# A change to a kernel

A Trainium2 kernel in Tile. Each change is traced through the code before it is run; then its result is given, and at the end why.

## The inputs

From the reference program:

~~~python
D_MODEL = 2048
BATCH = 1
SEQ = 256
DEPTH = 1
D_CONV = D_MODEL // 2
CONV_GROUPS = 16
CONV_WIDTH = 3
D_ATTN = D_MODEL - D_CONV
N_HEADS = 8
HEAD_DIM = D_ATTN // N_HEADS
D_MIX = D_CONV + D_ATTN
D_IN = 4 * D_CONV + 4 * D_ATTN
MOBA_BLOCK = 256
MOBA_TOPK = 3
Q_CHUNK = 64
EPS = 1e-6
kernel_name = "hymba_conv_moba_hybrid"
_drawn_inputs = setup_inputs
def setup_inputs(seed: int = 0) -> dict:
    key = jax.random.key(seed)
    ks = jax.random.split(key, 9)
    x = jax.random.normal(ks[0], (BATCH, SEQ, D_MODEL), jnp.float32)
    norm_gain = 1.0 + 0.1 * jax.random.normal(ks[1], (DEPTH, D_MODEL), jnp.float32)
    w_in = jax.random.normal(ks[2], (DEPTH, D_MODEL, D_IN), jnp.float32) * D_MODEL ** -0.5
    conv_w = jax.random.normal(ks[3], (DEPTH, CONV_WIDTH, D_CONV), jnp.float32) * CONV_WIDTH ** -0.5
    q_norm_gain = 1.0 + 0.1 * jax.random.normal(ks[4], (DEPTH, HEAD_DIM), jnp.float32)
    k_norm_gain = 1.0 + 0.1 * jax.random.normal(ks[5], (DEPTH, HEAD_DIM), jnp.float32)
    conv_out_gain = 1.0 + 0.1 * jax.random.normal(ks[6], (DEPTH, D_CONV), jnp.float32)
    attn_out_gain = 1.0 + 0.1 * jax.random.normal(ks[7], (DEPTH, D_ATTN), jnp.float32)
    w_out = jax.random.normal(ks[8], (DEPTH, D_MIX, D_MODEL), jnp.float32) * D_MIX ** -0.5
    return {"x": x, "norm_gain": norm_gain, "w_in": w_in, "conv_w": conv_w,
            "q_norm_gain": q_norm_gain, "k_norm_gain": k_norm_gain,
            "conv_out_gain": conv_out_gain, "attn_out_gain": attn_out_gain, "w_out": w_out}
def setup_inputs(seed=0):
    import zlib
    import numpy as np
    out = dict(_drawn_inputs(seed))
    spreads = {}
    factors = {}
    for name, (base, spread) in spreads.items():
        noise = np.random.default_rng([zlib.crc32(name.encode()), seed]).standard_normal(out[name].shape)
        drawn = base * np.exp(spread * noise) if base else spread * noise
        out[name] = __import__('jax').numpy.asarray(drawn.astype(out[name].dtype))
    for name, factor in factors.items():
        out[name] = (out[name] * factor).astype(out[name].dtype)
    return out
~~~

## The kernel

This version passes the check below.

~~~python
from contextlib import ExitStack
import numpy as np
import concourse.bass as bass
import concourse.tile as tile
from concourse import mybir
from concourse._compat import with_exitstack
from concourse.masks import make_identity
F32 = mybir.dt.float32
FR = mybir.dt.float32r
BF16 = mybir.dt.bfloat16
AF = mybir.ActivationFunctionType
OP = mybir.AluOpType
AX = mybir.AxisListType
P = 128
SEQ = 256
NT = SEQ // P
DM = 2048
KT = DM // P
DG = 1024
CW = 512
HD = 128
NH = DG // HD
HPC = CW // HD
PK = 2
EPS = 1e-6
MASKED = -3.0e38
ORDER = (("q", 0, 8), ("k", 0, 10), ("v", 0, 12), ("q", 1, 9), ("k", 1, 11), ("v", 1, 13),
         ("za", 0, 14), ("za", 1, 15),
         ("h", 0, 0), ("c", 0, 4), ("b", 0, 2), ("z", 0, 6),
         ("h", 1, 1), ("c", 1, 5), ("b", 1, 3), ("z", 1, 7))
G_IN, G_Q, G_K, G_C, G_A = 0, 16, 17, 18, 26
NPAR = 34
LEAD = 3
NWARM = 8
@with_exitstack
def hybrid_layer(ctx: ExitStack, tc: tile.TileContext, xT, x, w_in, w_out, par, conv_w, out):
    nc = tc.nc
    cst = ctx.enter_context(tc.tile_pool(name="cst", bufs=1))
    wp = ctx.enter_context(tc.tile_pool(name="wp", bufs=LEAD + 2))
    tp = ctx.enter_context(tc.tile_pool(name="tp", bufs=1))
    ps = ctx.enter_context(tc.tile_pool(name="ps", bufs=4, space=bass.MemoryType.PSUM))
    ctx.enter_context(tc.manual_schedule())
    def t2k(shape=(P, CW)):
        return tp.tile(list(shape), F32, name="t2k", bufs=14)
    def aux():
        return ps.tile([P, CW], F32, name="aux")
    prm = cst.tile([P, NPAR], F32, name="prm")
    warm = cst.tile([P, CW], BF16, name="warm")
    nc.vector.memset(warm, 0.0)
    a = aux()
    for i in range(NWARM):
        nc.tensor.matmul(a, warm[:, :P], warm, start=i == 0, stop=i == NWARM - 1)
    spark = cst.tile([P, 1], F32, name="spark")
    nc.scalar.activation(spark, warm[:, :1], AF.Copy)
    neg_half = cst.tile([P, NT * HPC], F32, name="neg_half")
    nc.gpsimd.memset(neg_half, -0.5)
    ident = cst.tile([P, P], F32, name="ident")
    make_identity(nc, ident)
    msk = cst.tile([P, 3, P], F32, name="msk")
    nc.gpsimd.memset(msk, 0.0)
    for b in (0, 2):
        nc.gpsimd.affine_select(out=msk[:, b], in_=msk[:, b], compare_op=OP.is_ge, fill=MASKED, base=0,
                                pattern=[[-1, P]], channel_multiplier=1)
    todo = {}
    def at(slot, f, *args):
        todo.setdefault(slot, []).append((f, args))
    def rsqrt_mean(dst, ssq, n, count):
        ms = tp.tile([P, NT * HPC], F32, name="ms", bufs=4)
        nc.vector.tensor_scalar(ms[:, :n], ssq, 1.0 / count, EPS, op0=OP.mult, op1=OP.add)
        nc.gpsimd.tensor_tensor(dst, ms[:, :n], neg_half[:, :n], op=OP.pow)
    def sum_squares(dst, src):
        junk = tp.tile([P, CW], BF16, name="junk", bufs=2)
        nc.scalar.activation(junk, src, AF.Square, accum_out=dst)
    xh = cst.tile([P, KT, SEQ], FR, name="xh")
    xl = cst.tile([P, KT, SEQ], FR, name="xl")
    x_raw = {}
    def load_xT(k, n):
        if k % PK == 0:
            x_raw[k // PK] = t2k((P, PK, SEQ))
        nc.sync.dma_start(x_raw[k // PK][:, k % PK:k % PK + n], xT[:, k:k + n])
        if k == 0:
            nc.sync.dma_start(prm, par)
    def split_x(k):
        src, g = x_raw[k // PK][:, k % PK], prm[:, G_IN + k:G_IN + k + 1]
        nc.scalar.activation(xh[:, k], src, AF.Copy, scale=g)
        nc.vector.scalar_tensor_tensor(xl[:, k], src, g, xh[:, k].bitcast(F32), op0=OP.mult, op1=OP.subtract)
    rx = cst.tile([P, NT], F32, name="rx")
    ssq_x = cst.tile([P, NT, DM // CW], F32, name="ssq_x")
    def load_x(n, t):
        r = t2k()
        nc.sync.dma_start(r, x[t * P:(t + 1) * P, n * CW:(n + 1) * CW])
        return r
    def x_squares(n, t, r):
        sum_squares(ssq_x[:, t, n:n + 1], r)
    def group_rms(r, ssq, n):
        tot = tp.tile([P, NT], F32, name="tot", bufs=2)
        nc.vector.tensor_reduce(tot, ssq, axis=AX.X, op=OP.add)
        rsqrt_mean(r, tot, NT, n)
    qkT, v_sb, o_sb, sq, ssq_h, r_h, qn = {}, {}, {}, {}, {}, {}, {}
    den = cst.tile([P, NT, NH], F32, name="den")
    rden = cst.tile([P, NT, NH], F32, name="rden")
    scale = HD ** -0.5
    def head_squares(key, t, acc):
        sq[key, t] = tp.tile([P, HPC, HD], F32, name="sq", bufs=2)
        nc.scalar.activation(sq[key, t], acc, AF.Square)
    def head_rms(key):
        ssq_h[key] = tp.tile([P, NT, HPC], F32, name="ssq", bufs=2)
        for t in range(NT):
            nc.vector.tensor_reduce(ssq_h[key][:, t], sq.pop((key, t)), axis=AX.X, op=OP.add)
            nc.vector.tensor_scalar(ssq_h[key][:, t], ssq_h[key][:, t], rx[:, t:t + 1], rx[:, t:t + 1],
                                    op0=OP.mult, op1=OP.mult)
        r_h[key] = tp.tile([P, NT, HPC], F32, name="r", bufs=2)
        rsqrt_mean(r_h[key].rearrange("p t h -> p (t h)"), ssq_h[key].rearrange("p t h -> p (t h)"), NT * HPC, HD)
    def head_norm(key, t, acc):
        f = tp.tile([P, HPC], F32, name="f", bufs=2)
        nc.vector.tensor_scalar(f, r_h[key][:, t], rx[:, t:t + 1], None, op0=OP.mult)
        qn[key, t] = t2k((P, HPC, HD))
        nc.vector.tensor_mul(qn[key, t], acc.rearrange("p (h d) -> p h d", h=HPC),
                             f[:, :, None].to_broadcast([P, HPC, HD]))
    def head_transposes(key, t, col):
        a = aux()
        for i in range(HPC):
            nc.tensor.transpose(a[:, i * P:(i + 1) * P], qn[key, t][:, i], ident)
        if t == 0:
            qkT[key] = tp.tile([P, HPC, SEQ], F32, name="qkT", bufs=4)
        return a
    def head_transposed(key, t, col, a):
        nc.scalar.activation(qkT[key][:, :, t * P:(t + 1) * P], a.rearrange("d (h t) -> d h t", h=HPC), AF.Copy,
                             scale=prm[:, col:col + 1])
    def then(slot, f, g, *args):
        r = f(*args)
        at(slot, g, *args, r)
    sc, mx, pr, pT = {}, {}, {}, {}
    def scores(h):
        c, i = divmod(h, HPC)
        q, k = qkT["q", c], qkT["k", c]
        a = sc[h] = aux()
        nc.tensor.matmul(a[:, :P], q[:, i, :P], k[:, i, :P], start=True, stop=True)
        nc.tensor.matmul(a[:, P:3 * P], q[:, i, P:], k[:, i, :], start=True, stop=True)
    parts = ((0, slice(0, P)), (1, slice(P, 3 * P)))
    def mask(h):
        s = pr[h] = tp.tile([P, 3 * P], F32, name="s", bufs=3)
        mx[h] = tp.tile([P, NT], F32, name="mx", bufs=2)
        m = msk.rearrange("p b k -> p (b k)")
        for t, sl in parts:
            nc.vector.tensor_tensor_reduce(out=s[:, sl], in0=sc[h][:, sl], in1=m[:, sl], scale=-scale, scalar=3.0e38,
                                           op0=OP.add, op1=OP.min, accum_out=mx[h][:, t:t + 1])
    def exponent(h):
        p = tp.tile([P, 3 * P], F32, name="p", bufs=3)
        for t, sl in parts:
            nc.scalar.activation(p[:, sl], pr[h][:, sl], AF.Exp, scale=-1.0, bias=mx[h][:, t:t + 1],
                                 accum_out=den[:, t, h:h + 1])
        pr[h] = p
    def p_transposes(h):
        nc.vector.reciprocal(rden[:, :, h], den[:, :, h])
        a = pT[h] = aux()
        for b in range(3):
            nc.tensor.transpose(a[:, b * P:(b + 1) * P], pr[h][:, b * P:(b + 1) * P], ident)
    def p_transposed(h):
        a, pT[h] = pT[h], tp.tile([P, 3 * P], F32, name="pT", bufs=2)
        nc.scalar.activation(pT[h], a[:, :3 * P], AF.Copy)
    def attend(h):
        c, i = divmod(h, HPC)
        a = sc[h] = aux()
        v0, v1 = (v_sb[c, t][:, i * HD:(i + 1) * HD] for t in range(NT))
        nc.tensor.matmul(a[:, :HD], pT[h][:, :P], v0, start=True, stop=True)
        nc.tensor.matmul(a[:, HD:2 * HD], pT[h][:, P:2 * P], v0, start=True, stop=False)
        nc.tensor.matmul(a[:, HD:2 * HD], pT[h][:, 2 * P:], v1, start=False, stop=True)
    def attended(h):
        c, i = divmod(h, HPC)
        if i == 0:
            for t in range(NT):
                o_sb[c, t] = t2k((P, HPC, HD))
        for t in range(NT):
            nc.scalar.activation(o_sb[c, t][:, i], sc[h][:, t * HD:(t + 1) * HD], AF.Copy, scale=rden[:, t, h:h + 1])
    yh = cst.tile([P, KT, SEQ], FR, name="yh")
    yl = cst.tile([P, KT, SEQ], FR, name="yl")
    ssq_a = cst.tile([P, NT, 2], F32, name="ssq_a")
    ssq_c = cst.tile([P, NT, 2], F32, name="ssq_c")
    r_a = cst.tile([P, NT], F32, name="r_a")
    r_c = cst.tile([P, NT], F32, name="r_c")
    ys = {}
    def y_gate(key, r, t, o, z):
        y = ys[key, t] = t2k()
        nc.vector.scalar_tensor_tensor(y, o, r[:, t:t + 1], z, op0=OP.mult, op1=OP.mult)
    def y_transposes(key, b, kt, col):
        a = aux()
        for j in range(2):
            for t in range(NT):
                nc.tensor.transpose(a[:, (j * NT + t) * P:(j * NT + t + 1) * P],
                                    ys[key, t][:, (b + j) * P:(b + j + 1) * P], ident)
        return a
    def y_transposed(key, b, kt, col, a):
        for j in range(2):
            src, g = a[:, j * SEQ:(j + 1) * SEQ], prm[:, col + j:col + j + 1]
            nc.scalar.activation(yh[:, kt + j], src, AF.Copy, scale=g)
            nc.vector.scalar_tensor_tensor(yl[:, kt + j], src, g, yh[:, kt + j].bitcast(F32),
                                           op0=OP.mult, op1=OP.subtract)
    def y_out(slot, key, kt, col):
        for b in (0, 2):
            at(slot + b // 2, then, slot + b // 2 + 1, y_transposes, y_transposed, key, b, kt + b, col + b)
    def flat(o):
        return o.rearrange("p h d -> p (h d)")
    h_sb, u_sb, cv, yc, z_sb, cw, sh = {}, {}, {}, {}, {}, {}, {}
    def conv_weights(c):
        cw[c] = tp.tile([P, 3, CW], F32, name="cw", bufs=1)
        nc.gpsimd.dma_start(cw[c], conv_w[:, c * CW:(c + 1) * CW].partition_broadcast(P))
    def shift(c):
        for s in (1, 2):
            for t in range(NT):
                sh[c, s, t] = t2k()
            nc.vector.memset(sh[c, s, 0][:s], 0.0)
            nc.gpsimd.dma_start(sh[c, s, 1][:s], u_sb[c, 0][P - s:])
            for t in range(NT):
                nc.gpsimd.dma_start(sh[c, s, t][s:112 + s], u_sb[c, t][:112])
                nc.gpsimd.dma_start(sh[c, s, t][112 + s:], u_sb[c, t][112:P - s])
    def conv_now(c, t):
        cv[c, t] = t2k()
        nc.vector.tensor_mul(cv[c, t], u_sb[c, t], cw[c][:, 2])
    def conv_tap(c, t, s):
        nc.vector.tensor_mul(sh[c, s, t], sh[c, s, t], cw[c][:, 2 - s])
        nc.vector.tensor_add(cv[c, t], cv[c, t], sh[c, s, t])
    def scaled(dst, key, c, t, acc, func, tag="t2k"):
        d = dst[key] = t2k() if tag == "t2k" else tp.tile([P, CW], F32, name=tag, bufs=4)
        nc.scalar.activation(d, acc, func, scale=rx[:, t:t + 1])
    def gated(dst, c, t, acc, other):
        d = dst[c, t] = t2k()
        nc.vector.scalar_tensor_tensor(d, acc, rx[:, t:t + 1], other[c, t], op0=OP.mult, op1=OP.mult)
    def finish(name, c, accs, e):
        T = range(NT)
        if name in ("q", "k"):
            key, col = (name, c), G_Q if name == "q" else G_K
            for t in T:
                at(e + 1, head_squares, key, t, accs[t])
                at(e + 4 + t, head_norm, key, t, accs[t])
                at(e + 6 + t, then, e + 7 + t, head_transposes, head_transposed, key, t, col)
            at(e + 2, head_rms, key)
        elif name == "v":
            for t in T:
                at(e + 1, scaled, v_sb, (c, t), c, t, accs[t], AF.Copy, "v")
            for i in range(HPC):
                h, b = c * HPC + i, e + 2 + 2 * i
                for d, f in enumerate((scores, mask, exponent, p_transposes, p_transposed, attend, attended)):
                    at(b + d, f, h)
        elif name == "h":
            for t in T:
                at(e + 1, scaled, h_sb, (c, t), c, t, accs[t], AF.Copy)
        elif name == "za":
            for t in T:
                at(e + 1, scaled, z_sb, ("a", c, t), c, t, accs[t], AF.Silu)
        elif name == "z":
            for t in T:
                at(e + 1, scaled, z_sb, ("c", c, t), c, t, accs[t], AF.Silu)
                at(e + 2, lambda c=c, t=t: y_gate(("c", c), r_c, t, yc[c, t], z_sb["c", c, t])) if c else None
        elif name == "c":
            for t in T:
                at(e + 1, gated, u_sb, c, t, accs[t], h_sb)
                at(e + 2, conv_now, c, t)
                for s in (1, 2):
                    at(e + 3 + 2 * t + s, conv_tap, c, t, s)
            at(e + 2, shift, c)
        elif name == "b":
            for t in T:
                at(e + 1, gated, yc, c, t, accs[t], cv)
                at(e + 2, lambda c=c, t=t: sum_squares(ssq_c[:, t, c:c + 1], yc[c, t]))
    ends = {(name, c): (n + 1) * (KT // PK) - 1 for n, (name, c, _) in enumerate(ORDER)}
    half = KT // 2
    attn_ks, conv_ks = list(range(half, KT, PK)), list(range(0, half, PK))
    pieces = [(w_in[col], "x", n, k) for n, (_, _, col) in enumerate(ORDER) for k in range(0, KT, PK)]
    for n, ks in ((0, attn_ks), (1, attn_ks), (0, conv_ks), (1, conv_ks), (2, attn_ks + conv_ks),
                  (3, attn_ks + conv_ks)):
        pieces += [(w_out[n], "y", n, k) for k in ks]
    NX = len(ORDER) * (KT // PK)
    raws, ws = {}, {}
    def load(j):
        if j < len(pieces):
            src, _, _, k = pieces[j]
            raw = raws[j] = wp.tile([P, PK, CW], F32, name="raw")
            if j < SINGLE:
                for i in range(PK):
                    nc.sync.dma_start(raw[:, i:i + 1], src[:, k + i:k + i + 1])
                    load_xT(k + i, 1)
                return
            if j < KT // PK:
                load_xT(k, PK)
            nc.sync.dma_start(raw, src[:, k:k + PK])
    def split(j):
        if j < len(pieces):
            raw = raws.pop(j)
            wh = wp.tile([P, PK, CW], FR, name="wh")
            wl = wp.tile([P, PK, CW], FR, name="wl")
            ws[j] = (wh, wl)
            for i in range(PK):
                if j < SINGLE:
                    nc.scalar.activation(wh[:, i], raw[:, i], AF.Copy)
                    nc.vector.tensor_tensor(wl[:, i], raw[:, i], wh[:, i].bitcast(F32), op=OP.subtract)
                if j < KT // PK:
                    split_x(j * PK + i)
            if j >= SINGLE:
                nc.scalar.activation(wh, raw, AF.Copy)
                nc.vector.tensor_tensor(wl, raw, wh.bitcast(F32), op=OP.subtract)
    def products(accs, ah, al, k, w, i, first, last, toks=range(NT)):
        wh, wl = w
        for t in toks:
            sh, sl = (a[:, k, t * P:(t + 1) * P] for a in (ah, al))
            nc.tensor.matmul(accs[t], sh, wh[:, i], start=first, stop=False)
            nc.tensor.matmul(accs[t], sh, wl[:, i], start=False, stop=False)
            nc.tensor.matmul(accs[t], sl, wh[:, i], start=False, stop=last)
    res = {}
    def load_res(n):
        for t in range(NT):
            res[n, t] = load_x(n, t)
    def store(n, t, acc, eng):
        r = res[n, t]
        nc.vector.tensor_add(r, acc, r)
        eng.dma_start(out[t * P:(t + 1) * P, n * CW:(n + 1) * CW], r)
    LOADS = LEAD + 3
    SINGLE = 4
    for n in range(DM // CW):
        for t in range(NT):
            at(n + 1, then, n + 4, load_x, x_squares, n, t)
    at(8, group_rms, rx, ssq_x, DM)
    e = ends["za", 1]
    for c in range(2):
        for t in range(NT):
            at(max(ends["v", 1] + 18, e + 1), lambda c=c, t=t: sum_squares(ssq_a[:, t, c:c + 1], flat(o_sb[c, t])))
            at(e + 6 + c, lambda c=c, t=t: y_gate(("a", c), r_a, t, flat(o_sb[c, t]), z_sb["a", c, t]))
        y_out(e + 8 + 2 * c, ("a", c), half + c * HPC, G_A + c * HPC)
    at(e + 4, group_rms, r_a, ssq_a, DG)
    e = ends["b", 1]
    at(e + 3, group_rms, r_c, ssq_c, DG)
    for t in range(NT):
        at(e + 5, lambda t=t: y_gate(("c", 0), r_c, t, yc[0, t], z_sb["c", 0, t]))
    y_out(e + 6, ("c", 0), 0, G_C)
    y_out(ends["z", 1] + 3, ("c", 1), HPC, G_C + HPC)
    for j in range(LOADS):
        load(j)
    for j in range(LEAD):
        split(j)
    accs = {}
    for j, (_, what, n, k) in enumerate(pieces):
        load(j + LOADS)
        split(j + LEAD)
        key = what, n
        if key not in accs:
            accs[key] = [ps.tile([P, CW], F32, name="acc") for _ in range(NT)]
            if what == "y":
                at(j + 1, load_res, n)
        ah, al = (xh, xl) if what == "x" else (yh, yl)
        first, last = (0, KT - 1) if what == "x" else (half, half - 1)
        w, end = ws.pop(j), k + PK - 1 == last
        if j == len(pieces) - 1:
            for t in range(NT):
                for i in range(PK):
                    products(accs[key], ah, al, k + i, w, i, False, k + i == last, [t])
                store(n, t, accs[key][t], nc.sync)
        else:
            for i in range(PK):
                products(accs[key], ah, al, k + i, w, i, k + i == first, k + i == last)
            if end and what == "x":
                finish(*ORDER[n][:2], accs[key], j)
            elif end:
                for t in range(NT):
                    at(j + 1, store, n, t, accs[key][t], nc.gpsimd)
        if what == "x" and k == 0 and ORDER[n][0] == "h":
            at(j, conv_weights, ORDER[n][1])
        for f, args in todo.pop(j, ()):
            f(*args)
    assert not todo, sorted(todo)
def kernel(**inputs):
    import concourse.bacc as bacc
    from concourse.bass_utils import run_bass_kernel_spmd
    a = {n: np.asarray(v) for n, v in inputs.items()}
    x = np.ascontiguousarray(a["x"][0])
    def columns(w):
        return np.ascontiguousarray(w.reshape(KT, P, -1, CW).transpose(2, 1, 0, 3))
    def by_partition(v):
        return v.reshape(-1, P).T
    par = np.ascontiguousarray(np.concatenate(
        [by_partition(a[n][0]) for n in ("norm_gain", "q_norm_gain", "k_norm_gain", "conv_out_gain", "attn_out_gain")],
        axis=1))
    arrays = {
        "xT": np.ascontiguousarray(x.reshape(SEQ, KT, P).transpose(2, 1, 0)),
        "x": x,
        "w_in": columns(a["w_in"][0]),
        "w_out": columns(a["w_out"][0]),
        "par": par,
        "conv_w": np.ascontiguousarray(a["conv_w"][0]),
    }
    nc = bacc.Bacc("TRN2", target_bir_lowering=False, num_devices=1)
    args = [nc.dram_tensor(f"in_{n}_dram", v.shape, mybir.dt.from_np(v.dtype), kind="ExternalInput").ap()
            for n, v in arrays.items()]
    o = nc.dram_tensor("out_dram", (SEQ, DM), F32, kind="ExternalOutput").ap()
    with tile.TileContext(nc) as tc:
        hybrid_layer(tc, *args, o)
    r = run_bass_kernel_spmd(nc, [{f"in_{n}_dram": v for n, v in arrays.items()}], core_ids=[0])
    return r.results[0]["out_dram"].reshape(1, SEQ, DM)
~~~

## The check

Each version is built for the chip and then run in the instruction-level simulator with its race detector on. The run must end, and the outputs must be finite and agree with the reference within bounds. A version can fail by a data race, a semaphore race, a deadlock, NaN or inf, wrong values, a read of memory that it has not written, or a refusal by the build. The simulator fills memory that was never written with NaN and refuses most reads of bytes that still belong to an earlier tile. Tile gives a tile its slot at its first write; tiles of one tag take their slots in the order in which the code first writes them, while other ready work may be reordered; a deadlock over slots is found when the kernel is built.

## Change 1, to the kernel above

~~~diff
--- before.py
+++ after.py
@@ -21,29 +21,32 @@
 HD = 128
 NH = DG // HD
 HPC = CW // HD
-PK = 2
+GW = 2 * P
+NG = DG // GW
+GPT = GW // P
 EPS = 1e-6
 MASKED = -3.0e38
-ORDER = (("q", 0, 8), ("k", 0, 10), ("v", 0, 12), ("q", 1, 9), ("k", 1, 11), ("v", 1, 13),
-         ("za", 0, 14), ("za", 1, 15),
-         ("h", 0, 0), ("c", 0, 4), ("b", 0, 2), ("z", 0, 6),
-         ("h", 1, 1), ("c", 1, 5), ("b", 1, 3), ("z", 1, 7))
-G_IN, G_Q, G_K, G_C, G_A = 0, 16, 17, 18, 26
-NPAR = 34
+A_ORDER = [(name, c) for c in range(DG // CW) for name in "qkv"]
+B_ORDER = [("a", g) for g in range(NG)] + [(name, g) for g in range(NG) for name in "hcbz"]
+FIRST = {name: n * DG for n, name in enumerate("hbczqkva")}
+G_IN, G_Q, G_K, G_C, G_A, C_W = 0, 16, 17, 18, 26, 34
+NPAR = C_W + 3 * DG // P
 LEAD = 3
+LOADS = LEAD + 3
+SINGLE = 4
 NWARM = 8
 @with_exitstack
-def hybrid_layer(ctx: ExitStack, tc: tile.TileContext, xT, x, w_in, w_out, par, conv_w, out):
+def hybrid_layer(ctx: ExitStack, tc: tile.TileContext, xT, x, w_a, w_b, w_out, par, out):
     nc = tc.nc
     cst = ctx.enter_context(tc.tile_pool(name="cst", bufs=1))
     wp = ctx.enter_context(tc.tile_pool(name="wp", bufs=LEAD + 2))
     tp = ctx.enter_context(tc.tile_pool(name="tp", bufs=1))
-    ps = ctx.enter_context(tc.tile_pool(name="ps", bufs=4, space=bass.MemoryType.PSUM))
+    ps = ctx.enter_context(tc.tile_pool(name="ps", bufs=1, space=bass.MemoryType.PSUM))
     ctx.enter_context(tc.manual_schedule())
     def t2k(shape=(P, CW)):
-        return tp.tile(list(shape), F32, name="t2k", bufs=14)
+        return tp.tile(list(shape), F32, name="t2k", bufs=12)
     def aux():
-        return ps.tile([P, CW], F32, name="aux")
+        return ps.tile([P, CW], F32, name="aux", bufs=4)
     prm = cst.tile([P, NPAR], F32, name="prm")
     warm = cst.tile([P, CW], BF16, name="warm")
     nc.vector.memset(warm, 0.0)
@@ -54,6 +57,8 @@
     nc.scalar.activation(spark, warm[:, :1], AF.Copy)
     neg_half = cst.tile([P, NT * HPC], F32, name="neg_half")
     nc.gpsimd.memset(neg_half, -0.5)
+    ones = cst.tile([P, P], F32, name="ones")
+    nc.gpsimd.memset(ones, 1.0)
     ident = cst.tile([P, P], F32, name="ident")
     make_identity(nc, ident)
     msk = cst.tile([P, 3, P], F32, name="msk")
@@ -64,53 +69,72 @@
     todo = {}
     def at(slot, f, *args):
         todo.setdefault(slot, []).append((f, args))
-    def rsqrt_mean(dst, ssq, n, count):
-        ms = tp.tile([P, NT * HPC], F32, name="ms", bufs=4)
-        nc.vector.tensor_scalar(ms[:, :n], ssq, 1.0 / count, EPS, op0=OP.mult, op1=OP.add)
-        nc.gpsimd.tensor_tensor(dst, ms[:, :n], neg_half[:, :n], op=OP.pow)
-    def sum_squares(dst, src):
-        junk = tp.tile([P, CW], BF16, name="junk", bufs=2)
-        nc.scalar.activation(junk, src, AF.Square, accum_out=dst)
-    xh = cst.tile([P, KT, SEQ], FR, name="xh")
-    xl = cst.tile([P, KT, SEQ], FR, name="xl")
+    def then(slot, f, g, *args):
+        r = f(*args)
+        at(slot, g, *args, r)
+    def rsqrt(dst, ms):
+        nc.gpsimd.tensor_tensor(dst, ms, neg_half[:, :ms.shape[-1]], op=OP.pow)
+    sums = {}
+    def add_squares(key, src):
+        sq = tp.tile([P, CW], F32, name="sq", bufs=2)
+        nc.scalar.activation(sq, src, AF.Square)
+        if key not in sums:
+            s = sums[key] = cst.tile([P, SEQ], F32, name="sums_" + key)
+            nc.vector.tensor_add(s, sq[:, :SEQ], sq[:, SEQ:])
+        else:
+            for i in range(2):
+                nc.vector.tensor_add(sums[key], sums[key], sq[:, i * SEQ:(i + 1) * SEQ])
+    def token_sums(key):
+        a = aux()
+        for t in range(NT):
+            nc.tensor.matmul(a[:, t:t + 1], sums[key][:, t * P:(t + 1) * P], ones[:, :1], start=True, stop=True)
+        return a
+    xs = cst.tile([P, KT, 2, SEQ], FR, name="xs")
     x_raw = {}
     def load_xT(k, n):
-        if k % PK == 0:
-            x_raw[k // PK] = t2k((P, PK, SEQ))
-        nc.sync.dma_start(x_raw[k // PK][:, k % PK:k % PK + n], xT[:, k:k + n])
+        if k % 2 == 0:
+            x_raw[k // 2] = t2k((P, 2, SEQ))
+        nc.sync.dma_start(x_raw[k // 2][:, k % 2:k % 2 + n], xT[:, k:k + n])
         if k == 0:
             nc.sync.dma_start(prm, par)
     def split_x(k):
-        src, g = x_raw[k // PK][:, k % PK], prm[:, G_IN + k:G_IN + k + 1]
-        nc.scalar.activation(xh[:, k], src, AF.Copy, scale=g)
-        nc.vector.scalar_tensor_tensor(xl[:, k], src, g, xh[:, k].bitcast(F32), op0=OP.mult, op1=OP.subtract)
+        src, g = x_raw[k // 2][:, k % 2], prm[:, G_IN + k:G_IN + k + 1]
+        nc.scalar.activation(xs[:, k, 0], src, AF.Copy, scale=g)
+        nc.vector.scalar_tensor_tensor(xs[:, k, 1], src, g, xs[:, k, 0].bitcast(F32), op0=OP.mult, op1=OP.subtract)
     rx = cst.tile([P, NT], F32, name="rx")
-    ssq_x = cst.tile([P, NT, DM // CW], F32, name="ssq_x")
-    def load_x(n, t):
-        r = t2k()
-        nc.sync.dma_start(r, x[t * P:(t + 1) * P, n * CW:(n + 1) * CW])
-        return r
-    def x_squares(n, t, r):
-        sum_squares(ssq_x[:, t, n:n + 1], r)
-    def group_rms(r, ssq, n):
-        tot = tp.tile([P, NT], F32, name="tot", bufs=2)
-        nc.vector.tensor_reduce(tot, ssq, axis=AX.X, op=OP.add)
-        rsqrt_mean(r, tot, NT, n)
-    qkT, v_sb, o_sb, sq, ssq_h, r_h, qn = {}, {}, {}, {}, {}, {}, {}
-    den = cst.tile([P, NT, NH], F32, name="den")
-    rden = cst.tile([P, NT, NH], F32, name="rden")
+    rxb = cst.tile([P, SEQ], F32, name="rxb")
+    rx2b = cst.tile([P, SEQ], F32, name="rx2b")
+    def x_rms(a):
+        ms = tp.tile([P, NT], F32, name="ms_x", bufs=1)
+        nc.vector.tensor_scalar(ms, a[:, :NT], 1.0 / DM, EPS, op0=OP.mult, op1=OP.add)
+        rsqrt(rx, ms)
+    def x_diagonal():
+        d = t2k((P, SEQ))
+        for t in range(NT):
+            nc.vector.tensor_scalar(d[:, t * P:(t + 1) * P], ident, rx[:, t:t + 1], None, op0=OP.mult)
+        return d
+    def x_rows(d):
+        a = aux()
+        nc.tensor.matmul(a[:, :SEQ], ones, d, start=True, stop=True)
+        return a
+    def x_rowed(a):
+        nc.scalar.activation(rxb, a[:, :SEQ], AF.Copy)
+        nc.scalar.activation(rx2b, a[:, :SEQ], AF.Square)
+    qkT, v_sb, sq, ssq_h, r_h, qn = {}, {}, {}, {}, {}, {}
+    oT = cst.tile([P, NH, SEQ], F32, name="oT")
     scale = HD ** -0.5
     def head_squares(key, t, acc):
         sq[key, t] = tp.tile([P, HPC, HD], F32, name="sq", bufs=2)
         nc.scalar.activation(sq[key, t], acc, AF.Square)
     def head_rms(key):
-        ssq_h[key] = tp.tile([P, NT, HPC], F32, name="ssq", bufs=2)
+        ssq = tp.tile([P, NT, HPC], F32, name="ssq", bufs=2)
         for t in range(NT):
-            nc.vector.tensor_reduce(ssq_h[key][:, t], sq.pop((key, t)), axis=AX.X, op=OP.add)
-            nc.vector.tensor_scalar(ssq_h[key][:, t], ssq_h[key][:, t], rx[:, t:t + 1], rx[:, t:t + 1],
-                                    op0=OP.mult, op1=OP.mult)
+            nc.vector.tensor_reduce(ssq[:, t], sq.pop((key, t)), axis=AX.X, op=OP.add)
+            nc.vector.tensor_scalar(ssq[:, t], ssq[:, t], rx[:, t:t + 1], rx[:, t:t + 1], op0=OP.mult, op1=OP.mult)
         r_h[key] = tp.tile([P, NT, HPC], F32, name="r", bufs=2)
-        rsqrt_mean(r_h[key].rearrange("p t h -> p (t h)"), ssq_h[key].rearrange("p t h -> p (t h)"), NT * HPC, HD)
+        ms = tp.tile([P, NT * HPC], F32, name="ms", bufs=2)
+        nc.vector.tensor_scalar(ms, ssq.rearrange("p t h -> p (t h)"), 1.0 / HD, EPS, op0=OP.mult, op1=OP.add)
+        rsqrt(r_h[key].rearrange("p t h -> p (t h)"), ms)
     def head_norm(key, t, acc):
         f = tp.tile([P, HPC], F32, name="f", bufs=2)
         nc.vector.tensor_scalar(f, r_h[key][:, t], rx[:, t:t + 1], None, op0=OP.mult)
@@ -127,10 +151,7 @@
     def head_transposed(key, t, col, a):
         nc.scalar.activation(qkT[key][:, :, t * P:(t + 1) * P], a.rearrange("d (h t) -> d h t", h=HPC), AF.Copy,
                              scale=prm[:, col:col + 1])
-    def then(slot, f, g, *args):
-        r = f(*args)
-        at(slot, g, *args, r)
-    sc, mx, pr, pT = {}, {}, {}, {}
+    sc, mx, pr, pT, den = {}, {}, {}, {}, {}
     def scores(h):
         c, i = divmod(h, HPC)
         q, k = qkT["q", c], qkT["k", c]
@@ -147,12 +168,17 @@
                                            op0=OP.add, op1=OP.min, accum_out=mx[h][:, t:t + 1])
     def exponent(h):
         p = tp.tile([P, 3 * P], F32, name="p", bufs=3)
+        den[h] = tp.tile([P, NT], F32, name="den", bufs=2)
         for t, sl in parts:
             nc.scalar.activation(p[:, sl], pr[h][:, sl], AF.Exp, scale=-1.0, bias=mx[h][:, t:t + 1],
-                                 accum_out=den[:, t, h:h + 1])
+                                 accum_out=den[h][:, t:t + 1])
         pr[h] = p
+    def normalize(h):
+        rden = tp.tile([P, NT], F32, name="rden", bufs=2)
+        nc.vector.reciprocal(rden, den[h])
+        for t, sl in parts:
+            nc.vector.tensor_scalar(pr[h][:, sl], pr[h][:, sl], rden[:, t:t + 1], None, op0=OP.mult)
     def p_transposes(h):
-        nc.vector.reciprocal(rden[:, :, h], den[:, :, h])
         a = pT[h] = aux()
         for b in range(3):
             nc.tensor.transpose(a[:, b * P:(b + 1) * P], pr[h][:, b * P:(b + 1) * P], ident)
@@ -163,207 +189,227 @@
         c, i = divmod(h, HPC)
         a = sc[h] = aux()
         v0, v1 = (v_sb[c, t][:, i * HD:(i + 1) * HD] for t in range(NT))
-        nc.tensor.matmul(a[:, :HD], pT[h][:, :P], v0, start=True, stop=True)
-        nc.tensor.matmul(a[:, HD:2 * HD], pT[h][:, P:2 * P], v0, start=True, stop=False)
-        nc.tensor.matmul(a[:, HD:2 * HD], pT[h][:, 2 * P:], v1, start=False, stop=True)
+        nc.tensor.matmul(a[:, :SEQ], v0, pT[h][:, :SEQ], start=True, stop=False)
+        nc.tensor.matmul(a[:, P:SEQ], v1, pT[h][:, SEQ:], start=False, stop=True)
     def attended(h):
-        c, i = divmod(h, HPC)
-        if i == 0:
-            for t in range(NT):
-                o_sb[c, t] = t2k((P, HPC, HD))
-        for t in range(NT):
-            nc.scalar.activation(o_sb[c, t][:, i], sc[h][:, t * HD:(t + 1) * HD], AF.Copy, scale=rden[:, t, h:h + 1])
+        nc.scalar.activation(oT[:, h], sc[h][:, :SEQ], AF.Copy)
     yh = cst.tile([P, KT, SEQ], FR, name="yh")
     yl = cst.tile([P, KT, SEQ], FR, name="yl")
-    ssq_a = cst.tile([P, NT, 2], F32, name="ssq_a")
-    ssq_c = cst.tile([P, NT, 2], F32, name="ssq_c")
+    def split_y(y, kt, col):
+        for i in range(GPT):
+            src, g = y[:, i], prm[:, col + i:col + i + 1]
+            nc.scalar.activation(yh[:, kt + i], src, AF.Copy, scale=g)
+            nc.vector.scalar_tensor_tensor(yl[:, kt + i], src, g, yh[:, kt + i].bitcast(F32),
+                                           op0=OP.mult, op1=OP.subtract)
     r_a = cst.tile([P, NT], F32, name="r_a")
     r_c = cst.tile([P, NT], F32, name="r_c")
-    ys = {}
-    def y_gate(key, r, t, o, z):
-        y = ys[key, t] = t2k()
-        nc.vector.scalar_tensor_tensor(y, o, r[:, t:t + 1], z, op0=OP.mult, op1=OP.mult)
-    def y_transposes(key, b, kt, col):
-        a = aux()
-        for j in range(2):
-            for t in range(NT):
-                nc.tensor.transpose(a[:, (j * NT + t) * P:(j * NT + t + 1) * P],
-                                    ys[key, t][:, (b + j) * P:(b + j + 1) * P], ident)
-        return a
-    def y_transposed(key, b, kt, col, a):
-        for j in range(2):
-            src, g = a[:, j * SEQ:(j + 1) * SEQ], prm[:, col + j:col + j + 1]
-            nc.scalar.activation(yh[:, kt + j], src, AF.Copy, scale=g)
-            nc.vector.scalar_tensor_tensor(yl[:, kt + j], src, g, yh[:, kt + j].bitcast(F32),
-                                           op0=OP.mult, op1=OP.subtract)
-    def y_out(slot, key, kt, col):
-        for b in (0, 2):
-            at(slot + b // 2, then, slot + b // 2 + 1, y_transposes, y_transposed, key, b, kt + b, col + b)
-    def flat(o):
-        return o.rearrange("p h d -> p (h d)")
-    h_sb, u_sb, cv, yc, z_sb, cw, sh = {}, {}, {}, {}, {}, {}, {}
-    def conv_weights(c):
-        cw[c] = tp.tile([P, 3, CW], F32, name="cw", bufs=1)
-        nc.gpsimd.dma_start(cw[c], conv_w[:, c * CW:(c + 1) * CW].partition_broadcast(P))
-    def shift(c):
-        for s in (1, 2):
-            for t in range(NT):
-                sh[c, s, t] = t2k()
-            nc.vector.memset(sh[c, s, 0][:s], 0.0)
-            nc.gpsimd.dma_start(sh[c, s, 1][:s], u_sb[c, 0][P - s:])
-            for t in range(NT):
-                nc.gpsimd.dma_start(sh[c, s, t][s:112 + s], u_sb[c, t][:112])
-                nc.gpsimd.dma_start(sh[c, s, t][112 + s:], u_sb[c, t][112:P - s])
-    def conv_now(c, t):
-        cv[c, t] = t2k()
-        nc.vector.tensor_mul(cv[c, t], u_sb[c, t], cw[c][:, 2])
-    def conv_tap(c, t, s):
-        nc.vector.tensor_mul(sh[c, s, t], sh[c, s, t], cw[c][:, 2 - s])
-        nc.vector.tensor_add(cv[c, t], cv[c, t], sh[c, s, t])
-    def scaled(dst, key, c, t, acc, func, tag="t2k"):
-        d = dst[key] = t2k() if tag == "t2k" else tp.tile([P, CW], F32, name=tag, bufs=4)
-        nc.scalar.activation(d, acc, func, scale=rx[:, t:t + 1])
-    def gated(dst, c, t, acc, other):
-        d = dst[c, t] = t2k()
-        nc.vector.scalar_tensor_tensor(d, acc, rx[:, t:t + 1], other[c, t], op0=OP.mult, op1=OP.mult)
-    def finish(name, c, accs, e):
-        T = range(NT)
-        if name in ("q", "k"):
-            key, col = (name, c), G_Q if name == "q" else G_K
-            for t in T:
-                at(e + 1, head_squares, key, t, accs[t])
-                at(e + 4 + t, head_norm, key, t, accs[t])
-                at(e + 6 + t, then, e + 7 + t, head_transposes, head_transposed, key, t, col)
-            at(e + 2, head_rms, key)
-        elif name == "v":
-            for t in T:
-                at(e + 1, scaled, v_sb, (c, t), c, t, accs[t], AF.Copy, "v")
-            for i in range(HPC):
-                h, b = c * HPC + i, e + 2 + 2 * i
-                for d, f in enumerate((scores, mask, exponent, p_transposes, p_transposed, attend, attended)):
-                    at(b + d, f, h)
+    def a_rms(a):
+        ms = tp.tile([P, NT], F32, name="ms_a", bufs=1)
+        nc.vector.tensor_scalar(ms, a[:, :NT], 1.0 / DG, EPS, op0=OP.mult, op1=OP.add)
+        rsqrt(r_a, ms)
+    def c_rms(a):
+        ms = tp.tile([P, NT], F32, name="ms_c", bufs=1)
+        nc.vector.tensor_mul(ms, a[:, :NT], rx)
+        nc.vector.tensor_mul(ms, ms, rx)
+        nc.vector.tensor_scalar(ms, ms, 1.0 / DG, EPS, op0=OP.mult, op1=OP.add)
+        rsqrt(r_c, ms)
+    def c_rms2():
+        nc.vector.tensor_mul(r_c, r_c, rx)
+    h_sb, u_sb, cv, yc, z_sb = {}, {}, {}, {}, {}
+    def by_channel(rows):
+        return rows[:, None, :].to_broadcast([P, GPT, SEQ])
+    def added(acc):
+        d = t2k((P, GPT, SEQ))
+        nc.scalar.activation(d, acc[:, :, SEQ:], AF.Copy)
+        nc.vector.tensor_add(d, acc[:, :, :SEQ], d)
+        return d
+    def h_done(g, acc):
+        h_sb[g] = added(acc)
+    def h_scaled(g):
+        nc.vector.tensor_mul(h_sb[g], h_sb[g], by_channel(rx2b))
+    def c_done(g, acc):
+        u_sb[g] = added(acc)
+        nc.vector.tensor_mul(u_sb[g], u_sb[g], h_sb[g])
+    def conv(g):
+        cv[g] = t2k((P, GPT, SEQ))
+        for i in range(GPT):
+            w = [prm[:, C_W + tap * (DG // P) + g * GPT + i:][:, :1] for tap in range(3)]
+            nc.scalar.activation(cv[g][:, i], u_sb[g][:, i], AF.Copy, scale=w[2])
+            for s in (1, 2):
+                d = cv[g][:, i, s:]
+                nc.vector.scalar_tensor_tensor(d, u_sb[g][:, i, :SEQ - s], w[2 - s], d, op0=OP.mult, op1=OP.add)
+    def b_done(g, acc):
+        yc[g] = added(acc)
+        nc.vector.tensor_mul(yc[g], yc[g], cv[g])
+    def z_done(g, acc):
+        z_sb[g] = added(acc)
+        nc.vector.tensor_mul(z_sb[g], z_sb[g], by_channel(rxb))
+    def z_silu(g):
+        nc.scalar.activation(z_sb[g], z_sb[g], AF.Silu)
+    def z_gate(g, o, kt, col):
+        y = z_sb[g]
+        nc.vector.tensor_mul(y, y, o)
+        split_y(y, kt + g * GPT, col + g * GPT)
+    def v_done(c, t, acc):
+        v_sb[c, t] = tp.tile([P, CW], F32, name="v", bufs=4)
+        nc.scalar.activation(v_sb[c, t], acc, AF.Copy, scale=rx[:, t:t + 1])
+    def finish_a(name, c, acc, e):
+        key, col = (name, c), G_Q if name == "q" else G_K
+        late = X_RMS if (name, c) == A_ORDER[0] else 0
+        for t in range(NT):
+            if name == "v":
+                at(e + 1, v_done, c, t, acc[:, t])
+            else:
+                at(e + 1, head_squares, key, t, acc[:, t])
+                at(max(e + 4, late + 2) + t, head_norm, key, t, acc[:, t])
+                at(max(e + 6, late + 4) + t, then, max(e + 7, late + 5) + t, head_transposes, head_transposed, key, t, col)
+        if name != "v":
+            at(max(e + 2, late), head_rms, key)
+            return
+        for i in range(HPC):
+            h, b = c * HPC + i, e + 2 + 2 * i
+            for d, f in enumerate((scores, mask, exponent, normalize, p_transposes, p_transposed, attend, attended)):
+                at(b + d, f, h)
+    def finish_b(name, g, acc, e):
+        if name == "a":
+            at(e + 1, z_done, g, acc)
+            at(e + 2, z_silu, g)
+            at(A_DONE + 2 * g, lambda: z_gate(g, oT[:, g * GPT:(g + 1) * GPT], KT // 2, G_A))
         elif name == "h":
-            for t in T:
-                at(e + 1, scaled, h_sb, (c, t), c, t, accs[t], AF.Copy)
-        elif name == "za":
-            for t in T:
-                at(e + 1, scaled, z_sb, ("a", c, t), c, t, accs[t], AF.Silu)
-        elif name == "z":
-            for t in T:
-                at(e + 1, scaled, z_sb, ("c", c, t), c, t, accs[t], AF.Silu)
-                at(e + 2, lambda c=c, t=t: y_gate(("c", c), r_c, t, yc[c, t], z_sb["c", c, t])) if c else None
+            at(e + 1, h_done, g, acc)
+            at(e + 2, h_scaled, g)
         elif name == "c":
-            for t in T:
-                at(e + 1, gated, u_sb, c, t, accs[t], h_sb)
-                at(e + 2, conv_now, c, t)
-                for s in (1, 2):
-                    at(e + 3 + 2 * t + s, conv_tap, c, t, s)
-            at(e + 2, shift, c)
+            at(e + 1, c_done, g, acc)
+            at(e + 2, conv, g)
         elif name == "b":
-            for t in T:
-                at(e + 1, gated, yc, c, t, accs[t], cv)
-                at(e + 2, lambda c=c, t=t: sum_squares(ssq_c[:, t, c:c + 1], yc[c, t]))
-    ends = {(name, c): (n + 1) * (KT // PK) - 1 for n, (name, c, _) in enumerate(ORDER)}
-    half = KT // 2
-    attn_ks, conv_ks = list(range(half, KT, PK)), list(range(0, half, PK))
-    pieces = [(w_in[col], "x", n, k) for n, (_, _, col) in enumerate(ORDER) for k in range(0, KT, PK)]
-    for n, ks in ((0, attn_ks), (1, attn_ks), (0, conv_ks), (1, conv_ks), (2, attn_ks + conv_ks),
-                  (3, attn_ks + conv_ks)):
-        pieces += [(w_out[n], "y", n, k) for k in ks]
-    NX = len(ORDER) * (KT // PK)
+            at(e + 1, b_done, g, acc)
+            at(e + 2, lambda: add_squares("c", yc[g]))
+        else:
+            at(e + 1, z_done, g, acc)
+            at(e + 2, z_silu, g)
+            at(e + 3, lambda: z_gate(g, yc[g], 0, G_C))
+    units = [("A", n, w_a[n], KT) for n in range(len(A_ORDER))] + [("B", n, w_b[n], KT) for n in range(len(B_ORDER))]
+    units += [("Y", (n, k), w_out[n, :, k:k + KT // 2], KT // 2) for k in (KT // 2, 0) for n in range(DM // CW)]
+    pieces = []
+    for kind, n, w, kts in units:
+        pk, cols = (4, GW) if kind == "B" else (2, CW)
+        pieces += [(kind, n, w[:, k:k + pk], k, k + pk == kts, pk, cols) for k in range(0, kts, pk)]
     raws, ws = {}, {}
     def load(j):
-        if j < len(pieces):
-            src, _, _, k = pieces[j]
-            raw = raws[j] = wp.tile([P, PK, CW], F32, name="raw")
-            if j < SINGLE:
-                for i in range(PK):
-                    nc.sync.dma_start(raw[:, i:i + 1], src[:, k + i:k + i + 1])
-                    load_xT(k + i, 1)
-                return
-            if j < KT // PK:
-                load_xT(k, PK)
-            nc.sync.dma_start(raw, src[:, k:k + PK])
+        if j >= len(pieces):
+            return
+        _, _, src, _, _, pk, cols = pieces[j]
+        raw = raws[j] = wp.tile([P, pk, cols], F32, name="raw")
+        if j < SINGLE:
+            for i in range(2):
+                nc.sync.dma_start(raw[:, i:i + 1], src[:, i:i + 1])
+                load_xT(2 * j + i, 1)
+            return
+        if j < KT // 2:
+            load_xT(2 * j, 2)
+        nc.sync.dma_start(raw, src)
     def split(j):
-        if j < len(pieces):
-            raw = raws.pop(j)
-            wh = wp.tile([P, PK, CW], FR, name="wh")
-            wl = wp.tile([P, PK, CW], FR, name="wl")
-            ws[j] = (wh, wl)
-            for i in range(PK):
-                if j < SINGLE:
-                    nc.scalar.activation(wh[:, i], raw[:, i], AF.Copy)
-                    nc.vector.tensor_tensor(wl[:, i], raw[:, i], wh[:, i].bitcast(F32), op=OP.subtract)
-                if j < KT // PK:
-                    split_x(j * PK + i)
-            if j >= SINGLE:
-                nc.scalar.activation(wh, raw, AF.Copy)
-                nc.vector.tensor_tensor(wl, raw, wh.bitcast(F32), op=OP.subtract)
-    def products(accs, ah, al, k, w, i, first, last, toks=range(NT)):
-        wh, wl = w
-        for t in toks:
-            sh, sl = (a[:, k, t * P:(t + 1) * P] for a in (ah, al))
-            nc.tensor.matmul(accs[t], sh, wh[:, i], start=first, stop=False)
-            nc.tensor.matmul(accs[t], sh, wl[:, i], start=False, stop=False)
-            nc.tensor.matmul(accs[t], sl, wh[:, i], start=False, stop=last)
+        if j >= len(pieces):
+            return
+        raw = raws.pop(j)
+        wh = wp.tile(list(raw.shape), FR, name="wh")
+        wl = wp.tile(list(raw.shape), FR, name="wl")
+        ws[j] = (wh, wl)
+        if j < SINGLE:
+            for i in range(2):
+                nc.scalar.activation(wh[:, i], raw[:, i], AF.Copy)
+                nc.vector.tensor_tensor(wl[:, i], raw[:, i], wh[:, i].bitcast(F32), op=OP.subtract)
+                split_x(2 * j + i)
+            return
+        if j < KT // 2:
+            for i in range(2):
+                split_x(2 * j + i)
+        nc.scalar.activation(wh, raw, AF.Copy)
+        nc.vector.tensor_tensor(wl, raw, wh.bitcast(F32), op=OP.subtract)
+    def by_token(acc, sh, sl, w, i, first, last, cols=slice(0, CW)):
+        wh, wl = (a[:, i, cols] for a in w)
+        nc.tensor.matmul(acc, sh, wh, start=first, stop=False)
+        nc.tensor.matmul(acc, sh, wl, start=False, stop=False)
+        nc.tensor.matmul(acc, sl, wh, start=False, stop=last)
+    def by_chan(acc, k, w, i, first, last):
+        for b in range(GPT):
+            wh, wl = (a[:, i, b * P:(b + 1) * P] for a in w)
+            nc.tensor.matmul(acc[:, b], wh, xs[:, k].rearrange("p s t -> p (s t)"), start=first, stop=False)
+            nc.tensor.matmul(acc[:, b, :SEQ], wl, xs[:, k, 0], start=False, stop=last)
     res = {}
     def load_res(n):
         for t in range(NT):
-            res[n, t] = load_x(n, t)
-    def store(n, t, acc, eng):
-        r = res[n, t]
-        nc.vector.tensor_add(r, acc, r)
-        eng.dma_start(out[t * P:(t + 1) * P, n * CW:(n + 1) * CW], r)
-    LOADS = LEAD + 3
-    SINGLE = 4
-    for n in range(DM // CW):
-        for t in range(NT):
-            at(n + 1, then, n + 4, load_x, x_squares, n, t)
-    at(8, group_rms, rx, ssq_x, DM)
-    e = ends["za", 1]
-    for c in range(2):
-        for t in range(NT):
-            at(max(ends["v", 1] + 18, e + 1), lambda c=c, t=t: sum_squares(ssq_a[:, t, c:c + 1], flat(o_sb[c, t])))
-            at(e + 6 + c, lambda c=c, t=t: y_gate(("a", c), r_a, t, flat(o_sb[c, t]), z_sb["a", c, t]))
-        y_out(e + 8 + 2 * c, ("a", c), half + c * HPC, G_A + c * HPC)
-    at(e + 4, group_rms, r_a, ssq_a, DG)
-    e = ends["b", 1]
-    at(e + 3, group_rms, r_c, ssq_c, DG)
-    for t in range(NT):
-        at(e + 5, lambda t=t: y_gate(("c", 0), r_c, t, yc[0, t], z_sb["c", 0, t]))
-    y_out(e + 6, ("c", 0), 0, G_C)
-    y_out(ends["z", 1] + 3, ("c", 1), HPC, G_C + HPC)
+            r = res[n, t] = t2k()
+            nc.sync.dma_start(r, x[t * P:(t + 1) * P, n * CW:(n + 1) * CW])
+    def gather(n, t, acc, r, cols=slice(0, CW)):
+        d = res[n, t][:, cols]
+        nc.vector.scalar_tensor_tensor(d, acc, r[:, t:t + 1], d, op0=OP.mult, op1=OP.add)
+    def store(n, t, eng, cols=slice(0, CW)):
+        eng.dma_start(out[t * P:(t + 1) * P, n * CW + cols.start:n * CW + cols.stop], res[n, t][:, cols])
+    ends = {}
+    for j, (kind, n, _, _, last, _, _) in enumerate(pieces):
+        if last:
+            ends[kind, n] = j
+    for j in range(KT // 2):
+        at(j + 1, lambda j=j: add_squares("x", x_raw[j]))
+    X_RMS = KT // 2 + 3
+    at(X_RMS - 1, then, X_RMS, lambda: token_sums("x"), x_rms)
+    e = ends["A", 1]
+    at(e, then, e + 8, x_diagonal, lambda d: at(e + 9, x_rowed, x_rows(d)))
+    A_DONE = max(ends["A", len(A_ORDER) - 1] + 18, ends["B", NG - 1] + 3)
+    for g in range(NG):
+        at(ends["A", len(A_ORDER) - 1] + 12 + 2 * g, lambda g=g: add_squares("a", oT[:, g * GPT:(g + 1) * GPT]))
+    at(A_DONE + 4, then, A_DONE + 5, lambda: token_sums("a"), a_rms)
+    e = ends["B", len(B_ORDER) - 2]
+    at(e + 4, then, e + 5, lambda: token_sums("c"), c_rms)
+    at(e + 7, c_rms2)
     for j in range(LOADS):
         load(j)
     for j in range(LEAD):
         split(j)
-    accs = {}
-    for j, (_, what, n, k) in enumerate(pieces):
+    acc = None
+    for j, (kind, n, _, k, last, pk, _) in enumerate(pieces):
         load(j + LOADS)
         split(j + LEAD)
-        key = what, n
-        if key not in accs:
-            accs[key] = [ps.tile([P, CW], F32, name="acc") for _ in range(NT)]
-            if what == "y":
-                at(j + 1, load_res, n)
-        ah, al = (xh, xl) if what == "x" else (yh, yl)
-        first, last = (0, KT - 1) if what == "x" else (half, half - 1)
-        w, end = ws.pop(j), k + PK - 1 == last
-        if j == len(pieces) - 1:
-            for t in range(NT):
-                for i in range(PK):
-                    products(accs[key], ah, al, k + i, w, i, False, k + i == last, [t])
-                store(n, t, accs[key][t], nc.sync)
+        if k == 0:
+            acc = ps.tile([P, 2, CW], F32, name="acc", bufs=2)
+        w = ws.pop(j)
+        if kind == "B":
+            for i in range(pk):
+                by_chan(acc, k + i, w, i, k + i == 0, last and i == pk - 1)
+            if last:
+                finish_b(*B_ORDER[n], acc, j)
+        elif kind == "A":
+            for i in range(pk):
+                for t in range(NT):
+                    tok = slice(t * P, (t + 1) * P)
+                    by_token(acc[:, t], xs[:, k + i, 0, tok], xs[:, k + i, 1, tok], w, i, k + i == 0,
+                             last and i == pk - 1)
+            if last:
+                finish_a(*A_ORDER[n], acc, j)
         else:
-            for i in range(PK):
-                products(accs[key], ah, al, k + i, w, i, k + i == first, k + i == last)
-            if end and what == "x":
-                finish(*ORDER[n][:2], accs[key], j)
-            elif end:
+            n, k0 = n
+            tail = k0 == 0 and n == DM // CW - 1
+            if tail and k == 0:
+                acc = {(t, c): aux() for t in range(NT) for c in range(1 + t)}
+            if k0 and k == 0:
+                at(j, load_res, n)
+            if not tail:
+                order = [(i, t, slice(0, CW), acc[:, t]) for i in range(pk) for t in range(NT)]
+            else:
+                order = [(i, t, slice(c * CW // (1 + t), (c + 1) * CW // (1 + t)), acc[t, c][:, :CW // (1 + t)])
+                         for t, c in acc for i in range(pk)]
+            for i, t, c, ac in order:
+                tok = slice(t * P, (t + 1) * P)
+                by_token(ac, yh[:, k0 + k + i, tok], yl[:, k0 + k + i, tok], w, i, k + i == 0, last and i == pk - 1, c)
+                if tail and last and i == pk - 1:
+                    gather(n, t, ac, r_c, c)
+                    store(n, t, nc.sync, c)
+            if last and not tail:
                 for t in range(NT):
-                    at(j + 1, store, n, t, accs[key][t], nc.gpsimd)
-        if what == "x" and k == 0 and ORDER[n][0] == "h":
-            at(j, conv_weights, ORDER[n][1])
+                    at(j + 1, gather, n, t, acc[:, t], r_a if k0 else r_c)
+                    if not k0:
+                        at(j + 1, store, n, t, nc.gpsimd)
         for f, args in todo.pop(j, ()):
             f(*args)
     assert not todo, sorted(todo)
@@ -372,20 +418,21 @@
     from concourse.bass_utils import run_bass_kernel_spmd
     a = {n: np.asarray(v) for n, v in inputs.items()}
     x = np.ascontiguousarray(a["x"][0])
-    def columns(w):
-        return np.ascontiguousarray(w.reshape(KT, P, -1, CW).transpose(2, 1, 0, 3))
+    def columns(w, firsts, width):
+        w = w.reshape(KT, P, -1)
+        return np.ascontiguousarray(np.stack([w[:, :, f:f + width].transpose(1, 0, 2) for f in firsts]))
     def by_partition(v):
         return v.reshape(-1, P).T
     par = np.ascontiguousarray(np.concatenate(
-        [by_partition(a[n][0]) for n in ("norm_gain", "q_norm_gain", "k_norm_gain", "conv_out_gain", "attn_out_gain")],
-        axis=1))
+        [by_partition(a[n][0]) for n in ("norm_gain", "q_norm_gain", "k_norm_gain", "conv_out_gain", "attn_out_gain")]
+        + [by_partition(a["conv_w"][0, tap]) for tap in range(3)], axis=1))
     arrays = {
         "xT": np.ascontiguousarray(x.reshape(SEQ, KT, P).transpose(2, 1, 0)),
         "x": x,
-        "w_in": columns(a["w_in"][0]),
-        "w_out": columns(a["w_out"][0]),
+        "w_a": columns(a["w_in"][0], [FIRST[name] + c * CW for name, c in A_ORDER], CW),
+        "w_b": columns(a["w_in"][0], [FIRST[name] + g * GW for name, g in B_ORDER], GW),
+        "w_out": columns(a["w_out"][0], range(0, DM, CW), CW),
         "par": par,
-        "conv_w": np.ascontiguousarray(a["conv_w"][0]),
     }
     nc = bacc.Bacc("TRN2", target_bir_lowering=False, num_devices=1)
     args = [nc.dram_tensor(f"in_{n}_dram", v.shape, mybir.dt.from_np(v.dtype), kind="ExternalInput").ap()
~~~

### Trace

1. Hunks in order.
 - Constants: `PK`, `ORDER` go; `GW=256`, `NG=4`, `GPT=2`, `A_ORDER`, `B_ORDER`, `FIRST`, `C_W=34`, `NPAR=58` come.
 - Signature: `w_a`, `w_b` replace `w_in`; `conv_w` goes, its columns move into `prm`.
 - Pools: `ps` bufs 1, `aux` bufs 4, `acc` [P,2,CW] bufs 2; `t2k` bufs 12 from 14.
 - New tiles: `ones`, `xs`, `rxb`, `rx2b`, `oT`, `sums_*`, `ms_x`, `ms_a`, `ms_c`; `den` and `rden` move from `cst` to `tp`.
 - x statistics: squares of `x_raw`, `token_sums`, `x_rms`, `x_diagonal`, `x_rows`, `x_rowed`.
 - Attention: `normalize` added, `attend` gives the transposed output.
 - Channel-major conv and gates replace the shift DMAs and y transposes.
 - Output: `gather` scales by `r_a`/`r_c`; the tail unit uses three `aux` tiles.
 - Scheduler slots, host packing.

2. PSUM space. `aux`: 4 × 2 KiB. `acc`: 2 × 512 × 4 = 4 KiB, two bufs, 8 KiB. Sum 16 KiB, eight banks, exactly full. Each of `acc[:, 0]` and `acc[:, 1]` is one bank.

3. Piece counts. An A unit has kts 16, pk 2, hence 8 pieces; six units give j = 0..47. A B unit has pk 4, hence 4 pieces; 20 units give j = 48..127. A Y unit has kts 8, pk 2, 4 pieces; eight units give j = 128..159. So `ends["A",0]` = 7, `ends["A",1]` = 15, `ends["A",5]` = 47, `ends["B",0]` = 51, `ends["B",18]` = 48+72+3 = 123.

4. Accumulation in `by_chan`. The first matmul at k = 0 starts a 512-column group in bank b; the `wl` product adds into columns 0..255 with start False. No other start lands in that bank within the unit. The page on PSUM in the Trainium skill says first_mm clears a whole bank's bits, and here only one does. `added` then sums both halves: wh·xh + wl·xh in the left, wh·xl in the right. The values are right.

5. `token_sums` issues two starts into one bank, columns 0 and 1. The second clears bits, not data, and nothing accumulates onto column 0 afterwards. `attend`: columns 0..255 start, then 128..255 add v1. Right for causal blocks, since `pT` columns 256..383 are the second-key block of the second token tile.

6. Who writes `rx`, and when? Only `x_rms`, by `rsqrt(rx, ms)`. It is queued by `at(X_RMS - 1, then, X_RMS, lambda: token_sums("x"), x_rms)` with `X_RMS = KT // 2 + 3` = 11. So the list of slot 10 holds `then`, and only while iteration 10 runs its list does `at(slot, g, *args, r)` append `x_rms` to slot 11.

7. Who first reads `rx`? `finish_a("q", 0, acc, 7)` runs in iteration 7. There `late` = 11 and `at(max(e + 2, late), head_rms, key)` is `at(11, head_rms, key)`, since max(9, 11) = 11. That append happens in iteration 7.

8. Does anything place `x_rms` ahead within slot 11? `todo.setdefault(slot, []).append((f, args))` only appends, and `for f, args in todo.pop(j, ()): f(*args)` runs in list order. No code before the loop puts `x_rms` in slot 11. The list is therefore `[head_rms, x_rms]`. `head_rms` issues `nc.vector.tensor_scalar(ssq[:, t], ssq[:, t], rx[:, t:t + 1], rx[:, t:t + 1], ...)` before any instruction that writes `rx` has been traced. Tile orders accesses by the traced order, so the later write becomes a successor of this read, not its source. The read is of never-written bytes. `head_norm` at 13 and 14 comes after the write, but `r_h` is already spoiled.

9. Second place: `rxb`, `rx2b`. `e = ends["A", 1]` = 15, then `at(e, then, e + 8, x_diagonal, lambda d: at(e + 9, x_rowed, x_rows(d)))`. The arguments `e` and `e + 8` are evaluated at once: slots 15 and 23. The body's `e + 9` is not; it reads the enclosing variable when slot 23 runs. By then `e = ends["B", len(B_ORDER) - 2]` has rebound it to 123. So `x_rowed` is queued for slot 132, not 24.

10. First readers of those rows: `z_done` for ("a", 0), at 51 + 1 = 52, reads `by_channel(rxb)`. `h_scaled` for ("h", 0): its unit is n = 4, end 67, slot 69, reading `rx2b`. Both precede 132. This is a second read with no earlier write, on every schedule. Slot 132 is below 159, so `assert not todo` does not catch it.

11. The `aux` of `x_rows` stays held from slot 23 to 132. One of four is tied up; whether the other three suffice depends on slot reuse that the printed lines do not show. A slot deadlock is possible, but it is not established.

12. Remaining places. `add_squares` writes a [P,512] `sq` from a [P,2,256] source, equal element counts. The conv columns: `prm[:, C_W + tap * 8 + g * 2 + i:][:, :1]` tops out at 34+16+7 = 57 < 58. The conv's in-place `d` has matching in and out positions. The tail unit's `acc` tile is never written, so it takes no slot; its `aux` tiles are three of four. `y_gate` lambdas in `finish_b` close over parameters, so late binding does not bite there; `g` in the loop of `add_squares("a", ...)` is bound by default argument. GpSimd ops touch only SBUF.

13. Weighing. Two reads precede their only writer in traced order: `rx` in `head_rms` at slot 11, and `rxb`/`rx2b` from slot 52. Both are certain and independent of scheduling. The `rx` one is met first. NaN would be the consequence if the read were let through, and a slot deadlock or builder refusal is a lesser possibility. The forecast is a read of memory never written.

Verdict before the run: it reads memory that it has not written, or goes out of bounds (chance of passing: 3 in 100).

### Result

The version read memory that it had not written, or went out of bounds.

~~~text
RuntimeError: Attempt to read data for sbuf tensor rx_101 (id: 14) accessed memory that's uninitialized
~~~

## Trying a fix

Step 8 already found this: the uninitialized sbuf tensor rx_101 (id: 14) is rx, likely read by head_rms ahead of x_rms in slot 11. Slot 10 must hold x_rms. Step 9's e + 9 needs e bound at 15, also mended.

~~~diff
--- before.py
+++ after.py
@@ -354,7 +354,7 @@
         at(j + 1, lambda j=j: add_squares("x", x_raw[j]))
     X_RMS = KT // 2 + 3
-    at(X_RMS - 1, then, X_RMS, lambda: token_sums("x"), x_rms)
+    at(X_RMS - 2, then, X_RMS - 1, lambda: token_sums("x"), x_rms)
     e = ends["A", 1]
-    at(e, then, e + 8, x_diagonal, lambda d: at(e + 9, x_rowed, x_rows(d)))
+    at(e, then, e + 8, x_diagonal, lambda d, e=e: at(e + 9, x_rowed, x_rows(d)))
     A_DONE = max(ends["A", len(A_ORDER) - 1] + 18, ends["B", NG - 1] + 3)
     for g in range(NG):
~~~

The last x squares are traced in slot 8, the sums follow in 9, x_rms in 10 and head_rms in 11. The rows are written in slot 24, before their readers at 52 and 69. The aux tile of x_rows is now held for one slot instead of 109, so PSUM pressure falls and no tile is added. The remaining risk is a fault in the channel-major half that the early stop hid; the recounted slots and algebra show none. Chance of passing: 86 in 100.

The patched version passed the check.

The run confirms that both changed lines together pass; neither was tested alone, and the patched version was not run on a chip. It cures the order in the code and gives up one slot of room between the last x squares in slot 8 and `token_sums`. "Slot 10 must hold x_rms" is too strong: any order that traces `x_rms` ahead of `head_rms` would do. The printed code shows no further place to mend.

## Why change 1 failed

The deciding rule is that the entries of a slot run in the order in which they were appended, and that a write traced after a read cannot supply it. It comes from the code; the message confirms the unwritten read. In the passing kernel `at(8, group_rms, rx, ssq_x, DM)` stood a slot ahead of the first `head_rms`, at 9. By the code a chip would use whatever `rx` held, and scale the first q heads wrongly (not run).

The trace in hindsight. The forecast was right, by the right cause. Steps 6 to 8 decided it.

Step 12 is false in a name: "`y_gate` lambdas in `finish_b`" should read `z_gate`, since `y_gate` is removed by the diff. Its conclusion about late binding stands.

The second fault, in steps 9 and 10, was not shown by a run of its own: the first run stopped at `rx`, and the patched version binds `e` early. Step 11's deadlock doubt is settled by the check: a deadlock over slots is found when the kernel is built, and the failing version was built and got as far as a read in the run.

To carry over. Where a callback queues further work into a numbered slot, compare when writer and reader are appended to that slot, not only the slot numbers. Where such a callback is a lambda run later, check that every outer name it uses, like `e`, still holds the intended value.
